# A change to a kernel

A Trainium2 kernel in raw Bass. Each change is traced through the code before it is run; then its result is given, and at the end why.

## The inputs

From the reference program:

~~~python
D_MODEL = 1024
BATCH = 1
SEQ = 512
DEPTH = 1
N_META = 16
BLOCK = 128
MLA_HEADS = 8
QK_NOPE = 64
QK_ROPE = 32
V_HEAD = 64
Q_LORA = 256
KV_LORA = 128
ROPE_THETA = 10000.0
MLA_WIDTH = MLA_HEADS * V_HEAD
CONV_CH = 512
CONV_K = 31
CONV_WIDTH = CONV_CH
MIX_WIDTH = MLA_WIDTH + CONV_WIDTH
IN_COLS = 2 * CONV_CH + Q_LORA + KV_LORA + QK_ROPE
N_KEYS = 128
N_EXPERTS = N_KEYS * N_KEYS
PEER_HEADS = 8
PEER_DK = 128
PEER_DK_HALF = PEER_DK // 2
PEER_TOPK = 16
PEER_CHUNK = 128
NORM_EPS = 1e-6
N_HEADS = 16
HEAD_DIM = 64
ATTN_WIDTH = N_HEADS * HEAD_DIM
KV_LATENT = 128
IDX_HEADS = 8
IDX_DIM = 64
TOPK_MAX = 256
Q_BLOCK = 128
RNN_WIDTH = 1024
RNN_BLOCKS = 16
RNN_BLOCK_DIM = RNN_WIDTH // RNN_BLOCKS
CONV_WIDTH_2 = 4
LRU_C = 8.0
SPLITS = (ATTN_WIDTH, KV_LATENT, IDX_HEADS * IDX_DIM, IDX_DIM, IDX_HEADS, ATTN_WIDTH, RNN_WIDTH, RNN_WIDTH, 2 * D_MODEL)
IN_WIDTH = sum(SPLITS)
_drawn_inputs = setup_inputs
def setup_inputs(seed=0):
    out = dict(first_inputs(seed))
    for name, value in second_inputs(seed + 1).items():
        if name != "x":
            out[name + "_2"] = value
    return out
def setup_inputs(seed=0):
    import zlib
    import numpy as np
    out = dict(_drawn_inputs(seed))
    spreads = {}
    factors = {'g_q': 3.404,
     'g_conv_ln': 2.803,
     'b_conv_ln': 3.157,
     'g_out_attn': 3.22,
     'g_out_conv': 3.092,
     'g_ffn_norm': 5.393,
     'norm_gain_2': 3.874,
     'b_merge_2': 28.15,
     'kv_norm_gain_2': 8.0,
     'idx_ln_gain_2': 5.772,
     'idx_ln_bias_2': 6.702,
     'conv_b_2': 7.345,
     'b_rg_a_2': 64.0,
     'b_rg_x_2': 64.0,
     'final_norm_gain_2': 31.141}
    for name, (base, spread) in spreads.items():
        noise = np.random.default_rng([zlib.crc32(name.encode()), seed]).standard_normal(out[name].shape)
        drawn = base * np.exp(spread * noise) if base else spread * noise
        out[name] = __import__('jax').numpy.asarray(drawn.astype(out[name].dtype))
    for name, factor in factors.items():
        out[name] = (out[name] * factor).astype(out[name].dtype)
    return out
~~~

## The kernel

This version passes the check below. Parts that the changes do not touch are left out, as marked.

~~~python
from contextlib import ExitStack
import numpy as np
import concourse.bass as bass
from concourse import mybir
F32 = mybir.dt.float32
F32R = mybir.dt.float32r
BF16 = mybir.dt.bfloat16
U32 = mybir.dt.uint32
ALU = mybir.AluOpType
ACT = mybir.ActivationFunctionType
AX = mybir.AxisListType
D = 1024
META = 16
S = 512
T = META + S
KT = D // 128
# ... lines 17 to 31 left out
SPILLED = 9
# ... lines 33 to 37 left out
FETCH = 128
# ... lines 39 to 46 left out
SC = 1.0 / (96.0 ** 0.5)
W_IN, W_OUT, W_Q, W_SPILL, W_EXP = 0, 12, 20, 28, 28 + 8 * SPILLED
# ... lines 49 to 84 left out
class Signal:
    def __init__(self, sem, step=1):
        self.sem, self.step = sem, step
        self.count, self.counts, self.planned = 0, {}, False
    def tell(self, *events):
        self.count += self.step
        for event in events:
            self.counts[event] = self.count
        return self.sem, self.step
    def at(self, *event):
        event = event[0] if len(event) == 1 else event
        return self.sem, self.counts[event] if self.planned else 1
class Plan:
    def step(self, *args, **kwargs):
        return self
    wait_ge = then_inc = dma_start = matmul = transpose = activation = copy = mul = sqrt = memset = step
    tensor_tensor = tensor_scalar = scalar_tensor_tensor = tensor_tensor_scan = tensor_reduce = step
    tensor_copy = reciprocal = max = max_index = match_replace = indirect_dma_start = step
def build_program(nc, hT, wstream, gains, consts, trig, w_uq, w_ukv, keys, w_uk, w_uv, w_rg, u_rows, v_rows, out):
    gdram = nc.dram_tensor("g_scratch", (128, BLOCKS, 128, 32), F32, kind="Internal").ap()
    adram = nc.dram_tensor("a_scratch", (128, SPILLED * 8, REST), F32, kind="Internal").ap()
    ctx = ExitStack()
    signals = []
    def signal(name, step=1):
        s = Signal(ctx.enter_context(nc.semaphore(name)), step)
        signals.append(s)
        return s
    def sb(stack, name, shape, dt=F32):
        return stack.enter_context(nc.sbuf_tensor(name, shape, dt))
    banks = [ctx.enter_context(nc.psum_tensor(f"bank{i}", [128, 512], F32)) for i in range(4)]
    wide = [ctx.enter_context(nc.psum_tensor(f"wide{i}", [128, 1024], F32)) for i in range(2)]
    h = sb(ctx, "h", [128, KT, T])
    X = ExitStack()
# ... lines 118 to 124 stand in the diff
    wl = [sb(ctx, f"wl{i}", [128, 1024], F32R) for i in range(NSPLIT)]
    gn = sb(ctx, "gn", [128, NG])
    cst = sb(ctx, "cst", [128, 1024])
# ... lines 128 to 147 left out
    A = ExitStack()
    trg = sb(A, "trg", [128, T])
    uq = sb(A, "uq", [128, 2048])
    ukv = sb(A, "ukv", [128, 1024])
    cq = sb(A, "cq", [128, 3, T])
    cqn = sb(A, "cqn", [128, 3, T])
    kr = sb(A, "kr", [128, T])
    hc = sb(A, "hc", [128, 4, PADC + T])
    vt = sb(A, "vt", [128, 5, 512])
    kTh = [sb(A, f"kTh{i}", [128, T]) for i in range(2)]
    qTh = [sb(A, f"qTh{i}", [128, 512]) for i in range(2)]
    Pb = [sb(A, f"P{i}", [128, T]) for i in range(4)]
    PTb = [sb(A, f"PT{i}", [128, 640]) for i in range(3)]
    mx = [sb(A, f"mx{i}", [128, 4]) for i in range(6)]
    attn = sb(A, "attn", [128, 4, 512])
    co = sb(A, "co", [128, 4, 512])
# ... lines 164 to 170 stand in the diff
    iota_psum = wide[1][:, 0:128]
    eidx = diag[:, 0, :].bitcast(U32)
    egate, eact, eweight = diag[:, 1, :], diag[:, 2, :], diag[:, 3, :]
# ... lines 174 to 210 left out
    E = ExitStack()
    mixed = sb(E, "mixed", [128, 8, 512])
    ckvT = sb(E, "ckvT", [128, 512])
    ckv = sb(E, "ckv", [128, 4, 128])
    dt_ = [sb(E, f"dt{i}", [128, 128 * (i + 1)]) for i in range(1, 4)]
    uv = sb(E, "uv", [128, 16, 64])
    R = ExitStack()
# ... lines 218 to 220 left out
    rg = sb(R, "rg", [128, 2, 8, 128])
# ... lines 222 to 233 left out
    G = ExitStack()
    qT = sb(G, "qT", [128, 8, 512])
    qlr = [sb(G, f"ql{i}", [128, 512]) for i in range(2)]
    ga = sb(G, "ga", [128, 8, 512])
    ma = sb(G, "ma", [128, 8, 512])
    uk = sb(G, "uk", [128, 8, 128])
# ... lines 240 to 246 left out
    halves = [wide[i // 2][:, 512 * (i % 2):512 * (i % 2) + 512] for i in range(4)]
# ... lines 248 to 258 left out
    gemm = signal("gemm")
# ... lines 260 to 268 left out
    v_mm, v_made = signal("v_mm"), signal("v_made")
    qk_mm, qk_act, qk_dve = signal("qk_mm"), signal("qk_act"), signal("qk_dve")
    scored, row_max, softened, recip, normed = (signal(x) for x in ("scored", "row_max", "softened", "recip", "normed"))
    turned, turned_out, valued, out_scaled = (signal(x) for x in ("turned", "turned_out", "valued", "out_scaled"))
# ... lines 273 to 290 left out
    late_out = signal("late_out")
    lat_mm, lat_q, lat_p, lat_max, lat_soft = (signal(x) for x in ("lat_mm", "lat_q", "lat_p", "lat_max", "lat_soft"))
# ... lines 293 to 299 stand in the diff
    EXPERTS = list(expert_steps())
    U_STEPS = [(n, i) for what, n, i in EXPERTS if what == "U"]
    U_AT = {ni: j for j, ni in enumerate(U_STEPS)}
# ... lines 303 to 305 left out
    rb_oc = cqn[:, 0, :]
    PICKS = fetch_picks()
# ... lines 308 to 313 stand in the diff
    def on_vector(n):
        return n < 2 or W_EXP + 10 <= n < W_IDX and n % 2 == 1
# ... lines 316 to 323 left out
        at, taps = {}, []
# ... lines 325 to 341 left out
    def tensor(pe):
        tile = [0]
        bank_freed = {}
        def take(bank, *freed):
            for s, event in bank_freed.get(bank, ()):
                pe.wait_ge(*s.at(event))
            bank_freed[bank] = freed
# ... lines 349 to 355 left out
        def passes(o, s, xh, xl, a, b, x_ready, ks, shift, *told):
# ... lines 357 to 365 left out
            m.then_inc(*gemm.tell(*told))
# ... lines 367 to 376 left out
        def ones_sums(src, n, bank, col, first, name, rows=128, last=False):
            tts = token_tiles(n)
            for j, (a, m) in enumerate(tts):
                mm = pe.matmul(bank[0:m, col + j:col + j + 1], src[0:rows, a:a + m], ones[0:rows, 0:1],
                               start=first and j == 0, stop=last, skip_group_check=True)
            mm.then_inc(*sums.tell(name))
        def broadcast(name, n, bank):
            for j, (a, m) in enumerate(token_tiles(n)):
                pe.wait_ge(*spread.at(name, j))
                mm = pe.matmul(bank[:, a:a + m], ones[0:m, :], diag[0:m, j, 0:m], start=True, stop=True)
            mm.then_inc(*bcast.tell(name))
# ... lines 388 to 394 left out
        def first_products():
            bs = [[next_bank(("in", i, j), (z_out, ("in", i, j))) for j in range(2)] for i in range(2)]
            for i, k in [(0, 0)] + [(i, k + 1 - i) for k in range(KT - 1) for i in range(2)] + [(1, KT - 1)]:
# ... lines 398 to 405 left out
                for j, (a, b) in enumerate(CH):
# ... lines 407 to 410 left out
                    if k == KT - 1:
                        m.then_inc(*gemm.tell(("in", i, j), *([("tile", i)] if j else [])))
# ... lines 413 to 431 left out
        def project_q(hd, bank=banks[2], key=2):
            take(key, (qk_act, ("q", hd)), (qk_dve, ("qv", hd)))
            for k in range(2):
# ... lines 435 to 455 stand in the diff
                da, db = max(a, d0), min(b, cols)
                mm = pe.matmul(wb[:, da:db], identb[:, :], cmaskb[:, da - d0:db - d0], start=False, stop=True,
                               skip_group_check=True)
            mm.then_inc(*scored.tell(n))
        def turn(n):
            qt = UNITS[n][1]
            P = Pb[n % 4]
            pe.wait_ge(*normed.at(n))
            take(0, (turned_out, n))
            pe.transpose(wide[0][0:META, 640:768], P[:, 0:META], ident)
            for i in range(qt + 1):
                mm = pe.transpose(banks[0][:, i * 128:i * 128 + 128], P[:, META + i * 128:META + i * 128 + 128], ident)
# ... lines 468 to 484 stand in the diff
                take("wide1", (latent_norm, 1))
                broadcast("q", T, wide[1])
            if c == 2:
                project_q(0, wide[0], "wide0")
                project_k(0, 0, wide[1], "wide1")
# ... lines 490 to 494 left out
            if c == 0:
                pe.wait_ge(*mean.at("kv", 1))
                take("wide0", (latent_norm, 2))
                broadcast("kv", T, wide[0])
            if c == 1:
                pe.wait_ge(*ld_uq.at("uq"))
                pe.wait_ge(*ld_ukv.at("ukv"))
# ... lines 502 to 510 stand in the diff
            for k in range(31):
                pe.wait_ge(*tap_w.at(k))
                pe.matmul(banks[1][:, :], cd[k % ND][:, :], hc[:, 3, k:k + 512], start=k == 0,
                          stop=k == 30).then_inc(*tap_mm.tell(k))
                yield
        def conv_norms(n):
            if n == 23:
# ... lines 518 to 520 left out
                for c in range(4):
                    mm = pe.matmul(banks[1][:, :], inv512[:, :], co[:, c, :], start=c == 0, stop=c == 3)
                mm.then_inc(*conv_mean.tell("mean"))
# ... lines 524 to 529 left out
            if n == 31:
                pe.wait_ge(*mean.at("ln", 0))
                broadcast("ln", 512, banks[1])
        conv_mms = conv_taps()
        for n in range(len(UNITS) + 4):
            if 1 < n < len(UNITS):
                scores(n)
            if n > 0:
# ... lines 538 to 553 stand in the diff
        def half_out(half, m, x_ready):
            n = W_OUT + 4 * half + m // 2
            if m % 2 == 0:
                pe.wait_ge(*w_hi.at(n))
                pe.wait_ge(*w_lo.at(n))
            bank = next_bank(("out", half, m), (h_added, ("out", 1, m)) if half else (out_scaled, m))
            passes(bank[:, :], n % NSPLIT, XH, XL, 0, 512, x_ready, range(4 * half, 4 * half + 4),
# ... lines 561 to 565 left out
        for m in range(8):
            half_out(0, m, attention_ready if m == 0 else None)
            if m == 0:
# ... lines 569 to 573 left out
                pe.wait_ge(*turned_out.at(31))
# ... lines 575 to 606 left out
        def route(tt):
            q0 = tt * 128
            for half in range(2):
# ... lines 610 to 618 left out
                for i in range(4):
                    hd = half * 4 + i
                    for p in range(2):
                        mm = pe.matmul(wide[0][:, p * 512 + i * 128:p * 512 + i * 128 + 128],
                                       qp[64 * p:64 * p + 64, hd, q0:q0 + 128], ky[64 * p:64 * p + 64, hd, :],
                                       start=True, stop=True, skip_group_check=True)
                mm.then_inc(*key_mm.tell((tt, half)))
# ... lines 626 to 633 left out
            for i in range(3):
                mm = pe.transpose(bank[:, i * 128:i * 128 + 128], ijg[:, i, :], ident)
            mm.then_inc(*ijg_mm.tell(tt))
        def scatter(t0):
            for q in range(t0 // 4, t0 // 4 + 2):
                bank = next_bank(("scat", q), (scat_out, q))
                for i in range(4):
                    pe.wait_ge(*hot_gate.at(4 * q + i))
                    mm = pe.matmul(bank[:, i * 128:i * 128 + 128], hots[q % 4][1][:, i, :], hots[q % 4][0][:, i, :],
# ... lines 643 to 654 left out
        for what, n, i in EXPERTS:
# ... lines 656 to 658 left out
            else:
                product(WTH[n % 2], WTL[n % 2], *weighted(("V", n, i), (h_added, ("V", n, i))),
                        x_ready=wt_ready(n) if i == 0 else None)
                if (n, i) == (N_GROUPS - 2, 6):
                    pe.wait_ge(*row_sum_out.at("sbuf"))
                    pe.wait_ge(*picked.at("u", 127))
                    for k in range(KT):
                        mm = pe.transpose(wide[0][:, k * 128:k * 128 + 128], xtok[:, k, :], ident)
# ... lines 667 to 681 left out
        bank = next_bank("wx", (idx_out, ("wx",)))
        pe.wait_ge(*idx_step.at("w"))
        for j in range(4):
            mm = pe.matmul(bank[:, j * 8:j * 8 + 8], tmp[0][64:96, j * 128:j * 128 + 128], ident[64:96, 64:72],
                           start=True, stop=True, skip_group_check=True)
        mm.then_inc(*idx_mm.tell("wx"))
        bank = next_bank("mean", (idx_step, "centred"))
# ... lines 689 to 691 left out
        pe.wait_ge(*scaled.at("two", 7))
# ... lines 693 to 700 left out
        def latent_keys():
# ... lines 702 to 710 left out
            for j in range(4):
                mm = pe.transpose(bank[:, j * 128:j * 128 + 128], ckvT[:, j * 128:j * 128 + 128], ident)
            mm.then_inc(*idx_mm.tell("ckv_t"))
# ... lines 714 to 717 left out
        for pair in range(4):
# ... lines 719 to 733 left out
        pe.wait_ge(*ld_rg.at("rg"))
# ... lines 735 to 748 left out
        for what in ("q", "ga", "ma"):
            for m in range(8):
                product(XH, XL, *full((what, m), (late_out, (what, m))))
# ... lines 752 to 766 stand in the diff
            if qt == 0:
# ... lines 768 to 774 stand in the diff
            pe.wait_ge(*lat_norm.at(n))
            if n > 1:
                pe.wait_ge(*lat_turned.at(n - 2))
            for i in range(qt + 1):
                mm = pe.transpose(TB[n % 2][:, i * 128:i * 128 + 128], eP[n % 6][:, i * 128:i * 128 + 128], ident)
            mm.then_inc(*lat_mm.tell(("t", n)))
        def values2(n):
# ... lines 782 to 786 left out
            for i in range(qt + 1):
                mm = pe.matmul(o, ckv[:, i, :], ePT[n % 3][:, i * 128:i * 128 + 128], start=i == 0, stop=i == qt,
                               skip_group_check=True)
            mm.then_inc(*lat_mm.tell(("v", n)))
        def out_head(hd):
# ... lines 792 to 797 stand in the diff
            pe.matmul(PAIR[b0:b0 + 64, :], uv[:, hd, :], tmp[hd % 2][:, 0:512], start=True, stop=True,
                      skip_group_check=True).then_inc(*lat_mm.tell(("o", hd)))
        latent_q(0)
        for n in range(len(UNITS2) + 7):
            if n < len(UNITS2):
# ... lines 803 to 810 stand in the diff
                out_head(UNITS2[n - 6][0] - 1)
                out_head(UNITS2[n - 6][0])
        bank_freed.update({0: [(lat_p, 62)], 1: [(lat_p, 63)], 2: [(lat_o, 15)], 3: [(lat_gated, 7)]})
# ... lines 814 to 854 left out
    def scalar(act):
        tile = [0]
        def split_hi(n):
# ... lines 858 to 860 left out
            if n >= NSPLIT:
                act.wait_ge(*gemm.at("tile", n - NSPLIT))
            act.copy(wh[n % NSPLIT][:, :], wraw[n % NRAW][:, :]).then_inc(*w_hi.tell(n))
# ... lines 864 to 874 left out
        def to_rb(name, n, bank):
            act.wait_ge(*bcast.at(name))
            act.copy((rb_oc if name == "oc" else rb)[:, 0:n], bank[:, 0:n]).then_inc(*rb_ready.tell(name))
# ... lines 878 to 901 left out
        act.copy(identb[:, :], ident).then_inc(*consts_made.tell("identb"))
        act.copy(cmaskb[:, :], cmask).then_inc(*consts_made.tell("cmaskb"))
        act.mul(inv512[:, :], ones, 1.0 / 512.0).then_inc(*consts_made.tell("inv512"))
        act.mul(inv64[:, :], ones, 1.0 / 64.0).then_inc(*consts_made.tell("inv64"))
# ... lines 906 to 919 left out
        def tap_weights(n):
            for k in range(weights[0], min(weights[0] + n, 31)):
                if k >= ND:
                    act.wait_ge(*tap_mm.at(k - ND))
                act.mul(cd[k % ND][:, :], ident, g("conv_w", 3 * 31 + k)).then_inc(*tap_w.tell(k))
                weights[0] += 1
        def conv_evict():
            act.wait_ge(*tap_mm.at(30))
# ... lines 928 to 942 stand in the diff
            if n > 3:
                act.wait_ge(*turned.at(n - 4))
            act.activation(Pb[n % 4][:, 0:cols], wide[n % 2][:, 0:cols], ACT.Exp, bias=mx[n % 6][:, 0:1],
                           accum_out=mx[n % 6][:, 1:2]).then_inc(*softened.tell(n))
        def turn(n):
            cols = 128 * (UNITS[n][1] + 1)
            act.wait_ge(*turned.at(n))
            if n > 2:
                act.wait_ge(*valued.at(n - 3))
            act.copy(PTb[n % 3][0:META, 512:640], wide[0][0:META, 640:768])
            act.copy(PTb[n % 3][:, 0:cols], banks[0][:, 0:cols]).then_inc(*turned_out.tell(n))
        for c in range(4):
            stream()
            if c == 3:
                tap_weights(2)
            stream()
            if c == 2:
                project_q(0, wide[0])
                project_k(0, 0, wide[1])
            for j, (a, b) in enumerate(CH):
                u = tmp[(2 * c + 1) % 3]
                act.wait_ge(*gate_in.at(("u", c, j)))
# ... lines 965 to 970 stand in the diff
            if c == 1:
                for i in range(5):
                    m = META if i == 0 else 128
                    act.wait_ge(*v_mm.at(i))
                    act.copy(vt[0:m, i, :], bank_of["v", i][0:m, :]).then_inc(*v_made.tell(i))
# ... lines 976 to 994 left out
        act.wait_ge(*gemm.at("tile", W_OUT - 1))
        for n in range(len(UNITS) + 4):
            if 0 <= n - 3 < len(UNITS):
                turn(n - 3)
            if n < len(UNITS):
# ... lines 1000 to 1010 stand in the diff
            if n - 4 in (7, 15, 23, 31):
                pair = (n - 4) // 8
                act.wait_ge(*valued.at(n - 4))
                scaled_hi(XH[:, pair, 0:512], banks[3][:, :], g("g_oa", pair), "oa", pair)
                if pair == 0:
                    act.wait_ge(*latent_norm.at(2))
                if pair > 1:
                    act.wait_ge(*added.at("oa", pair - 1))
# ... lines 1019 to 1030 left out
        for c in range(4):
            act.wait_ge(*scaled.at("oc", c))
            act.copy(XH[:, 4 + c, 0:512], co[:, c, :]).then_inc(*x_hi.tell(("oc", c)))
# ... lines 1034 to 1053 left out
        for k in range(KT):
            act.wait_ge(*scaled.at("ffn", k))
            act.copy(XH[:, k, FETCH:S], tmps[k % 5][:, FETCH:S]).then_inc(*x_hi.tell(("ffn", k)))
# ... lines 1057 to 1059 left out
        act.wait_ge(*gemm.at("out", 1, 7))
        act.copy(xtok, wide[0][:, :].rearrange("p (k d) -> p k d", k=KT)).then_inc(*xtok_out.tell("sbuf"))
        act.copy(iota_psum, iota).then_inc(*iota_out.tell("psum"))
# ... lines 1063 to 1109 left out
        for half in range(2):
# ... lines 1111 to 1187 left out
        act.copy(ckvT[:, :], bank_of[("ckv",)][:, :]).then_inc(*idx_out.tell(("ckv",)))
        for n, (j, qt) in enumerate(HEAD_PAIRS):
# ... lines 1190 to 1205 left out
        def branch_in(c):
            stream()
            act.wait_ge(*gemm.at("xr", c))
            if c > 1:
                act.wait_ge(*branch_conv.at(c - 2, 3))
            act.copy(xrs[c % 2][:, 3:515], bank_of["xr", c][:, :]).then_inc(*branch_x.tell(c))
# ... lines 1212 to 1217 left out
        for c in range(8):
# ... lines 1219 to 1230 left out
            act.wait_ge(*gemm.at("gr", c))
# ... lines 1232 to 1234 left out
            if c < 7:
                stream()
                act.wait_ge(*gemm.at("mg", c))
# ... lines 1238 to 1248 left out
            act.copy(hgh[:, c, :], gr_[:, 0:512]).then_inc(*hg_hi.tell(c))
        for m in range(7, 8):
            stream()
            act.wait_ge(*gemm.at("mg", m))
# ... lines 1253 to 1256 left out
        for m in range(8):
            stream()
            act.wait_ge(*gemm.at("q", m))
            act.copy(qT[:, m, :], bank_of["q", m][:, :]).then_inc(*late_out.tell(("q", m)))
        act.wait_ge(*masked.at(3))
        for m in range(8):
            stream()
            act.wait_ge(*gemm.at("ga", m))
            act.activation(ga[:, m, :], bank_of["ga", m][:, :], ACT.Silu).then_inc(*late_out.tell(("ga", m)))
        for m in range(8):
            stream()
# ... lines 1268 to 1278 stand in the diff
                cols = 128 * (UNITS2[n - 3][1] + 1)
                act.wait_ge(*lat_mm.at("t", n - 3))
                if n > 5:
                    act.wait_ge(*lat_mm.at("v", n - 6))
                act.copy(ePT[(n - 3) % 3][:, 0:cols],
                         halves[(n - 3) % 2][:, 0:cols]).then_inc(*lat_turned.tell(n - 3))
            if n < len(UNITS2):
                hd, qt = UNITS2[n]
                cols = 128 * (qt + 1)
# ... lines 1288 to 1295 stand in the diff
                if hd > 1:
                    act.wait_ge(*lat_mm.at("o", hd - 2))
                act.copy(tmp[hd % 2][:, 0:512], (halves[3], banks[2])[hd % 2][:, :]).then_inc(*lat_o.tell(hd))
            if 0 <= n - 6 < len(UNITS2) and UNITS2[n - 6][1] == 3 and UNITS2[n - 6][0] % 2:
                c = UNITS2[n - 6][0] // 2
                act.wait_ge(*lat_gated.at(c))
                act.copy(XH[:, c, 0:512], tmp[2][:, 0:512]).then_inc(*x_hi.tell(("og", c)))
        for m in range(8):
            stream()
        act.wait_ge(*gemm.at("ya", 7))
        for m in range(8):
            act.wait_ge(*mixed_step.at("mix", m))
            act.copy(XH[:, m, 0:512], mixed[:, m, :]).then_inc(*x_hi.tell(("mix", m)))
# ... lines 1309 to 1321 left out
    def vector(dve):
        def statistic(name, n, bank, col, size, slot, after=None):
# ... lines 1324 to 1344 left out
        def diagonals(name, n, slot, after=None):
# ... lines 1346 to 1373 left out
        def evict(i):
            for j, (a, b) in enumerate(CH):
                dve.wait_ge(*gemm.at("in", i, j))
# ... lines 1377 to 1384 left out
        for j, (a, b) in enumerate(CH):
            u, v = tmp[(2 + 2 * j) % 3], tmp[(3 + 2 * j) % 3]
            dve.wait_ge(*gemm.at("in", 3, j))
            dve.wait_ge(*(rope_step.at("kr", 0) if j else x_lo_dve.at("in", 7)))
# ... lines 1389 to 1396 left out
            dve.tensor_tensor(kr[64:96, a:b], kr[64:96, a:b], u[64:96, a:b],
                              ALU.add).then_inc(*rope_step.tell(("kr", j)))
        statistic("q", T, wide[0], 0, 256, 2, after=("in", 4))
        statistic("kv", T, wide[0], 0, 128, 3)
        def taps(slot):
            for c, k in CONV_DVE.get(slot, ()):
# ... lines 1403 to 1409 left out
                    continue
                dve.wait_ge(*tap_dve.at(c, k - 1))
# ... lines 1412 to 1421 stand in the diff
                                     ALU.mult).then_inc(*qk_dve.tell(("qu", hd)))
            dve.scalar_tensor_tensor(v, bank[96:128, 0:512], SC, trg[96:128, META:T], ALU.mult,
                                     ALU.mult).then_inc(*qk_dve.tell(("qv", hd)))
            dve.wait_ge(*qk_dve.at("qv", hd))
            dve.tensor_tensor(qb[64:96, :], u, v, ALU.add).then_inc(*qk_dve.tell(("q", hd)))
# ... lines 1427 to 1435 stand in the diff
            if n > 5:
                dve.wait_ge(*normed.at(n - 6))
            dve.tensor_reduce(mx[n % 6][:, 0:1], wide[n % 2][:, 0:cols], AX.X, ALU.max,
                              negate=True).then_inc(*row_max.tell(n))
        def normalize(n):
            cols = META + 128 * (UNITS[n][1] + 1)
# ... lines 1442 to 1447 left out
            dve.tensor_scalar(P[:, 0:cols], P[:, 0:cols], m[:, 2:3], None, ALU.mult).then_inc(*normed.tell(n))
        for c in range(4):
# ... lines 1450 to 1456 left out
            for j, (a, b) in enumerate(CH):
                dve.wait_ge(*gemm.at("a", c, j))
# ... lines 1459 to 1468 left out
            for j, (a, b) in enumerate(CH):
                dve.wait_ge(*gemm.at("b", c, j))
# ... lines 1471 to 1474 left out
                dve.tensor_tensor(hc[:, c, PADC + a:PADC + b], v[:, a:b], u[:, a:b],
                                  ALU.mult).then_inc(*conv_in.tell((c, j)))
# ... lines 1477 to 1482 stand in the diff
                soften(1)
                normalize(0)
        def conv_norms(n):
            if n in (23, 24):
                dve.wait_ge(*conv_mean.at("mean"))
                for c in ((0, 1), (2, 3))[n - 23]:
                    dve.tensor_tensor(co[:, c, :], co[:, c, :], banks[1][:, :],
# ... lines 1490 to 1502 left out
        for n in range(len(UNITS) + 4):
            if n < len(UNITS):
# ... lines 1505 to 1515 stand in the diff
                pair = (n - 4) // 8
                dve.wait_ge(*squared.at("oa", pair))
                scaled_lo(XL[:, pair, 0:512], banks[3][:, :], g("g_oa", pair), XH[:, pair, 0:512], pair, "oa")
                if pair in (1, 2):
                    add_square(cq[:, 0, 0:512], cq[:, 2, 0:512], "oa", pair)
            conv_norms(n)
        def evict_scaled(m):
            u = tmp[m % 3][:, 0:512]
            dve.wait_ge(*gemm.at("out", 0, m))
# ... lines 1525 to 1551 left out
        for m in range(8):
# ... lines 1553 to 1556 left out
            dve.wait_ge(*gemm.at("out", 1, m))
# ... lines 1558 to 1563 left out
        for k in range(KT):
# ... lines 1565 to 1571 left out
            dve.wait_ge(*gemm.at("qp", k))
            dve.tensor_tensor(qp[:, k, :], bank_of["qp", k][:, :], rb[:, 0:512], ALU.mult).then_inc(*qp_made.tell(k))
            if k % 3 == 1:
                dve.wait_ge(*x_hi.at("ffn", k))
                minus_high(XL[:, k, FETCH:S], tmps[k % 5][:, FETCH:S],
                           XH[:, k, FETCH:S]).then_inc(*x_lo_dve.tell(("ffn", k)))
        dve.tensor_scalar(code[:, 0, :], iota[:, 0:16], 1.0, 128.0, ALU.add, ALU.mult).then_inc(*routed.tell("code 0"))
        dve.tensor_scalar(code[:, 1, :], iota[:, 0:16], 128.0, None, ALU.mult).then_inc(*routed.tell("code"))
        def route(tt):
            for half in range(2):
                units = [(wide[0][:, 512 * p + i * 128:512 * p + i * 128 + 128], 2 * (half * 4 + i) + p)
                         for i in range(4) for p in range(2)]
                yield
                dve.wait_ge(*key_mm.at((tt, half)))
# ... lines 1586 to 1840 left out
        for n, (j, qt) in enumerate(HEAD_PAIRS):
# ... lines 1842 to 1857 left out
        for qt in range(1, 4):
# ... lines 1859 to 1941 left out
        for qt in range(1, 4):
# ... lines 1943 to 1950 left out
        for n in range(len(UNITS2) + 7):
            if n < len(UNITS2):
                hd, qt = UNITS2[n]
                slope = float(np.exp2(np.float32(-8.0 * (hd + 1) / 16)))
                cols = 128 * (qt + 1)
# ... lines 1956 to 1963 left out
            if 0 <= n - 1 < len(UNITS2):
                cols = 128 * (UNITS2[n - 1][1] + 1)
# ... lines 1966 to 2105 left out
    def sync(sp):
# ... lines 2107 to 2185 left out
        sp.dma_start(uv[:, :, :], w_uv).then_inc(*ld_uv.tell("uv"))
        sp.dma_start(rg[:, :, :, :], w_rg).then_inc(*ld_rg.tell("rg"))
        stream(6 + 24 + 8)
        sp.wait_ge(*masked.at(3))
        sp.dma_start(uk[:, :, :], w_uk).then_inc(*ld_uk.tell("uk"))
# ... lines 2191 to 2194 left out
        sp.wait_ge(*st_out.at(KT - 1))
# ... lines 2196 to 2229 left out
def layouts(a):
# ... lines 2231 to 2252 left out
    parts.append(xr[0:1])
    for c in range(8):
        parts += [xr[c + 1:c + 2], gr[c:c + 1]] + ([mg[8 + c:9 + c]] if c < 7 else [])
    parts += [mg[15:16], rp]
    parts += [_tiles(q), _tiles(ga), mg[:8], _tiles(a["w_attn_proj_2"][0]), _tiles(a["w_out_2"][0])]
# ... lines 2258 to 2263 stand in the diff
    rg = zeros(128, 2, 8, 128)
    for i, n in enumerate(("w_rg_a_2", "w_rg_x_2")):
        w = a[n][0].reshape(8, 2, 64, 64).transpose(1, 2, 0, 3)
        rg[0:64, i, :, 0:64] = w[0]
        rg[64:128, i, :, 64:128] = w[1]
# ... lines 2269 to 2278 left out
    cols = []
    for name, n in GAINS:
        if name == "conv_w":
            cols.append(a["conv_w"][0].reshape(31, 4, 128).transpose(2, 1, 0).reshape(128, 124))
        elif name == "conv_w2":
            cols.append(a["conv_w_2"][0].reshape(4, 8, 128).transpose(2, 1, 0).reshape(128, 32))
        else:
            cols.append(_cols(gv[name]))
# ... lines 2287 to 2293 stand in the diff
    from concourse.bass_utils import run_bass_kernel_spmd as _run
    a = {k: np.asarray(v) for k, v in inputs.items()}
    arrays = {k: np.ascontiguousarray(v) for k, v in layouts(a).items()}
    nc = _bacc.Bacc("TRN2", target_bir_lowering=False, num_devices=1)
    args = {k: nc.dram_tensor(f"in_{k}", v.shape, F32, kind="ExternalInput").ap() for k, v in arrays.items()}
# ... lines 2299 to 2303 left out
~~~

## The check

Each version is built for the chip and then run in the instruction-level simulator with its race detector on. The run must end, and the outputs must be finite and agree with the reference within bounds. A version can fail by a data race, a semaphore race, a deadlock, NaN or inf, wrong values, a read of memory that it has not written, or a refusal by the build. The simulator fills memory that was never written with NaN and refuses most reads of bytes that still belong to an earlier tile.

## Change 1, to the kernel above

~~~diff
--- before.py
+++ after.py
@@ -118,7 +118,8 @@
     XH = sb(X, "XH", [128, KT, T], F32R)
     XL = sb(X, "XL", [128, KT, T], F32R)
     X.close()
-    xtok = sb(ctx, "xtok", [128, KT, T])[:, :, 0:FETCH]
+    below_XH = sb(ctx, "below_XH", [128, KT, T])
+    xtok = below_XH[:, :, 0:FETCH]
     below_XL = sb(ctx, "below_XL", [128, KT, T])
     wraw = [sb(ctx, f"wraw{i}", [128, 1024]) for i in range(NRAW)]
     wh = [sb(ctx, f"wh{i}", [128, 1024], F32R) for i in range(NSPLIT)]
@@ -164,7 +165,8 @@
     pq = sb(A, "pq", [128, 2, 512])
     cd = [sb(A, f"cd{i}", [128, 128]) for i in range(ND)]
     acc0 = attn[:, :, :].rearrange("p i t -> p (i t)")[:, 0:T]
-    ukv_v = ukv[:, :].rearrange("p (h e) -> p h e", h=8)[:, :, 64:128]
+    kTh += [below_XH[:, 4, :], below_XH[:, 5, :]]
+    qTh += [below_XH[:, 6, 0:512], below_XH[:, 7, 0:512]]
     A.close()
     P = ExitStack()
     fetched = [sb(P, f"fetched{i}", [128, D]) for i in range(NEARLY)]
@@ -293,7 +295,7 @@
     lat_recip, lat_norm, lat_turned, lat_o, lat_gated = (
         signal(x) for x in ("lat_recip", "lat_norm", "lat_turned", "lat_o", "lat_gated"))
     mixed_step = signal("mixed_step")
-    UNITS = [(hd, qt) for hd in range(8) for qt in range(4)]
+    UNITS = [(2 * pair + p, qt) for pair in range(4) for qt in range(4) for p in range(2)]
     UNITS2 = [(hd, qt) for hd in range(16) for qt in range(4)]
     HEAD_PAIRS = [(2 * pair + p, qt) for pair in range(4) for qt in range(1, 4) for p in range(2)]
     RELUED = [tmp[1], tmp[2], sq[0], rb, tmp[0]]
@@ -308,6 +310,8 @@
     PICKS_AT = fetch_schedule()
     ROWS = [what for what in PICKS if what[0] in ("u", "v")]
     SPILL_STEPS = [j for j, (n, i) in enumerate(U_STEPS) if ORDER[n] < SPILLED]
+    def qlr_of(hd):
+        return qT[:, hd // 2 - 1 + hd % 2, :] if hd // 2 % 2 else qlr[hd % 2][:, :]
     def hots_at(t0):
         q = t0 // 4
         return list(range(q if q == 0 else q + 2, min(q + 4, REST // 4)))
@@ -435,21 +439,21 @@
                 mm = pe.matmul(bank[:, 0:512], uq[:, hd * 256 + k * 128:hd * 256 + k * 128 + 128], cqn[:, k, META:T],
                                start=k == 0, stop=k == 1)
             mm.then_inc(*qk_mm.tell(("q", hd)))
-        def project_k(hd, half, bank=banks[2], key=2):
+        def project_k(pair, half, bank=banks[2], key=2):
             a, b = CH[half]
-            take(key, (qk_act, ("k", hd, half)))
-            pe.matmul(bank[0:64, 0:b - a], ukv[:, hd * 128:hd * 128 + 64], cqn[:, 2, a:b], start=True,
-                      stop=True).then_inc(*qk_mm.tell(("k", hd, half)))
+            take(key, (qk_act, ("k", pair, half)))
+            pe.matmul(bank[:, 0:b - a], ukv[:, pair * 128:pair * 128 + 128], cqn[:, 2, a:b], start=True,
+                      stop=True).then_inc(*qk_mm.tell(("k", pair, half)))
         def scores(n):
             hd, qt = UNITS[n]
             cols, d0 = META + 128 * (qt + 1), META + 128 * qt
-            wb, qb, kb = wide[n % 2], qTh[hd % 2], kTh[hd % 2]
+            wb, qb, kb = wide[n % 2], qTh[hd % 4], kTh[hd % 4]
             take(f"wide{n % 2}", (softened, n))
             if qt == 0:
                 pe.wait_ge(*qk_act.at("q", hd))
                 pe.wait_ge(*qk_dve.at("q", hd))
                 pe.wait_ge(*qk_dve.at("kr", hd))
-                pe.wait_ge(*qk_act.at("k", hd, 1))
+                pe.wait_ge(*qk_act.at("k", hd // 2, 1))
             for a, b in [(0, min(cols, 512))] + ([(512, cols)] if cols > 512 else []):
                 pe.matmul(wb[:, a:b], qb[0:96, qt * 128:qt * 128 + 128], kb[0:96, a:b], start=True, stop=False,
                           skip_group_check=True)
@@ -468,17 +472,20 @@
             mm.then_inc(*turned.tell(n))
         def values(n):
             hd, qt = UNITS[n]
-            pt, b0 = PTb[n % 3], 64 * (hd % 2)
-            if hd % 2 == 0 and qt == 0:
+            if qt == 0:
                 take(3, (squared, ("oa", hd // 2)), (x_lo_dve, ("oa", hd // 2)))
-            pe.wait_ge(*turned_out.at(n))
-            o = banks[3][b0:b0 + 64, qt * 128:qt * 128 + 128]
-            pe.matmul(o, vt[0:META, 0, hd * 64:hd * 64 + 64], pt[0:META, 512:640], start=True, stop=False,
-                      skip_group_check=True)
-            for i in range(qt + 1):
-                mm = pe.matmul(o, vt[:, 1 + i, hd * 64:hd * 64 + 64], pt[:, i * 128:i * 128 + 128], start=False,
-                               stop=i == qt, skip_group_check=True)
-            mm.then_inc(*valued.tell(n))
+            pe.wait_ge(*turned_out.at(n + 1))
+            units = [(vt[:, :, (hd + p) * 64:(hd + p) * 64 + 64], PTb[(n + p) % 3],
+                      banks[3][64 * p:64 * p + 64, qt * 128:qt * 128 + 128]) for p in range(2)]
+            for v, pt, o in units:
+                pe.matmul(o, v[0:META, 0, :], pt[0:META, 512:640], start=True, stop=False, skip_group_check=True)
+            for i in range(qt):
+                for v, pt, o in units:
+                    pe.matmul(o, v[:, 1 + i, :], pt[:, i * 128:i * 128 + 128], start=False, stop=False,
+                              skip_group_check=True)
+            for p, (v, pt, o) in enumerate(units):
+                pe.matmul(o, v[:, 1 + qt, :], pt[:, qt * 128:qt * 128 + 128], start=False, stop=True,
+                          skip_group_check=True).then_inc(*valued.tell(n + p))
         for c in range(4):
             product(XH, XL, *halves_of(("a", c), (gate_in, ("v", c))))
             if c == 0:
@@ -502,9 +509,10 @@
                 pe.wait_ge(*latent_norm.at(2))
                 for i, (a, m) in enumerate([(0, META)] + [(META + 128 * i, 128) for i in range(4)]):
                     bank = next_bank(("v", i), (v_made, i))
-                    pe.matmul(bank[0:m, :], cqn[:, 2, a:a + m], ukv_v, start=True, stop=True).then_inc(*v_mm.tell(i))
+                    pe.matmul(bank[0:m, :], cqn[:, 2, a:a + m], ukv[:, 512:1024], start=True, stop=True).then_inc(*v_mm.tell(i))
             if c == 2:
                 project_k(0, 1, wide[1], "wide1")
+                project_q(1, wide[0], "wide0")
         def conv_taps():
             take(1, (conv_out, 3))
             pe.wait_ge(*conv_in.at(3, 1))
@@ -538,16 +546,16 @@
                 next(conv_mms, None)
             if 0 <= n - 3 < len(UNITS):
                 turn(n - 3)
-            if n < len(UNITS) and UNITS[n][0] + 1 < 8:
-                hd, qt = UNITS[n]
-                if qt == 0:
-                    project_q(hd + 1)
-                elif qt < 3:
-                    project_k(hd + 1, qt - 1)
-            if 0 <= n - 4 < len(UNITS):
-                if n == 4:
+            if n < 24:
+                pair, step = n // 8 + 1, n % 8
+                if step in (0, 2):
+                    project_q(2 * pair + step // 2)
+                elif step in (4, 5):
+                    project_k(pair, step - 4)
+            if n > 4 and n % 2:
+                if n == 5:
                     pe.wait_ge(*v_made.at(4))
-                values(n - 4)
+                values(n - 5)
             if n < 16:
                 next(conv_mms, None)
             conv_norms(n)
@@ -752,15 +760,17 @@
         for b in range(4):
             take(b)
         LQ, SB, TB, OB, PAIR = halves[2], banks[0:2], halves[0:2], [halves[3], banks[2]], banks[3]
-        def latent_q(hd):
-            b0 = 64 * (hd % 2)
-            if hd == 0:
+        def latent_q(pair):
+            if pair == 0:
                 pe.wait_ge(*ld_uk.at("uk"))
                 pe.wait_ge(*idx_step.at("ckvn"))
             else:
-                pe.wait_ge(*lat_q.at(hd - 1))
-            pe.matmul(LQ, uk[b0:b0 + 64, hd // 2, :], qT[b0:b0 + 64, hd // 2, :], start=True,
-                      stop=True).then_inc(*lat_mm.tell(("q", hd)))
+                pe.wait_ge(*lat_q.at(2 * pair - 1))
+            if pair > 2:
+                pe.wait_ge(*lat_gated.at(pair - 3))
+            for p, bank in enumerate((LQ, PAIR)):
+                pe.matmul(bank[:, :], uk[64 * p:64 * p + 64, pair, :], qT[64 * p:64 * p + 64, pair, :], start=True,
+                          stop=True).then_inc(*lat_mm.tell(("q", 2 * pair + p)))
         def scores2(n):
             hd, qt = UNITS2[n]
             cols = 128 * (qt + 1)
@@ -768,7 +778,7 @@
                 pe.wait_ge(*lat_q.at(hd))
             if n > 1:
                 pe.wait_ge(*lat_p.at(n - 2))
-            pe.matmul(SB[n % 2][:, 0:cols], qlr[hd % 2][:, qt * 128:qt * 128 + 128], ckvT[:, 0:cols], start=True,
+            pe.matmul(SB[n % 2][:, 0:cols], qlr_of(hd)[:, qt * 128:qt * 128 + 128], ckvT[:, 0:cols], start=True,
                       stop=True).then_inc(*lat_mm.tell(("s", n)))
         def turn2(n):
             qt = UNITS2[n][1]
@@ -792,6 +802,8 @@
             b0 = 64 * (hd % 2)
             if hd % 2 == 0 and hd > 1:
                 pe.wait_ge(*lat_gated.at(hd // 2 - 1))
+            if hd % 2 == 0 and hd < 12:
+                pe.wait_ge(*lat_q.at(hd + 5))
             if hd == 0:
                 pe.wait_ge(*ld_uv.at("uv"))
             pe.wait_ge(*lat_o.at(hd))
@@ -803,8 +815,8 @@
                 scores2(n)
             if 0 <= n - 3 < len(UNITS2):
                 turn2(n - 3)
-            if n < len(UNITS2) and UNITS2[n][1] == 1 and UNITS2[n][0] + 1 < 16:
-                latent_q(UNITS2[n][0] + 1)
+            if n % 8 == 2 and n < 56:
+                latent_q(n // 8 + 1)
             if 0 <= n - 4 < len(UNITS2):
                 values2(n - 4)
             if 0 <= n - 6 < len(UNITS2) and UNITS2[n - 6][1] == 3 and UNITS2[n - 6][0] % 2:
@@ -928,15 +940,16 @@
             act.activation(co[:, 3, :], banks[1][:, :], ACT.Identity, bias=g("conv_b", 3)).then_inc(*conv_out.tell(3))
         def project_q(hd, bank):
             act.wait_ge(*qk_mm.at("q", hd))
-            if hd > 1:
-                act.wait_ge(*scored.at(4 * hd - 5))
-            act.mul(qTh[hd % 2][0:64, :], bank[0:64, 0:512], SC).then_inc(*qk_act.tell(("q", hd)))
-        def project_k(hd, half, bank):
+            if hd > 3:
+                act.wait_ge(*scored.at(8 * (hd // 2) - 9))
+            act.mul(qTh[hd % 4][0:64, :], bank[0:64, 0:512], SC).then_inc(*qk_act.tell(("q", hd)))
+        def project_k(pair, half, bank):
             a, b = CH[half]
-            act.wait_ge(*qk_mm.at("k", hd, half))
-            if hd > 1:
-                act.wait_ge(*scored.at(4 * hd - 5))
-            act.copy(kTh[hd % 2][0:64, a:b], bank[0:64, 0:b - a]).then_inc(*qk_act.tell(("k", hd, half)))
+            act.wait_ge(*qk_mm.at("k", pair, half))
+            if pair > 1:
+                act.wait_ge(*scored.at(8 * pair - 9))
+            act.copy(kTh[2 * pair % 4][0:64, a:b], bank[0:64, 0:b - a])
+            act.copy(kTh[2 * pair % 4 + 1][0:64, a:b], bank[64:128, 0:b - a]).then_inc(*qk_act.tell(("k", pair, half)))
         def soften(n):
             cols = META + 128 * (UNITS[n][1] + 1)
             act.wait_ge(*row_max.at(n))
@@ -965,6 +978,7 @@
                 act.activation(u[:, a:b], u[:, a:b], ACT.Sigmoid).then_inc(*gate_sig.tell((c, j)))
             if c == 2:
                 project_k(0, 1, wide[1])
+                project_q(1, wide[0])
             if c == 3:
                 soften(0)
                 soften(1)
@@ -1000,11 +1014,11 @@
                 hd, qt = UNITS[n]
                 if n > 1:
                     soften(n)
-                if hd + 1 < 8:
-                    if qt == 0:
-                        project_q(hd + 1, banks[2])
-                    elif qt < 3:
-                        project_k(hd + 1, qt - 1, banks[2])
+                pair, step = n // 8 + 1, n % 8
+                if pair < 4 and step in (0, 2):
+                    project_q(2 * pair + step // 2, banks[2])
+                elif pair < 4 and step in (4, 5):
+                    project_k(pair, step - 4, banks[2])
             tap_weights(2)
             if n == 16:
                 conv_evict()
@@ -1268,11 +1282,12 @@
             act.wait_ge(*gemm.at("ma", m))
             act.activation(ma[:, m, :], bank_of["ma", m][:, :], ACT.Sigmoid,
                            bias=g("b_merge", m)).then_inc(*late_out.tell(("ma", m)))
-        def latent_q(hd):
-            act.wait_ge(*lat_mm.at("q", hd))
-            if hd > 1:
-                act.wait_ge(*lat_mm.at("s", 4 * hd - 5))
-            act.mul(qlr[hd % 2][:, :], halves[2], 0.125).then_inc(*lat_q.tell(hd))
+        def latent_q(pair):
+            act.wait_ge(*lat_mm.at("q", 2 * pair + 1))
+            if pair > 1:
+                act.wait_ge(*lat_mm.at("s", 8 * pair - 9))
+            for p, bank in enumerate((halves[2], banks[3][:, :])):
+                act.mul(qlr_of(2 * pair + p), bank, 0.125).then_inc(*lat_q.tell(2 * pair + p))
         latent_q(0)
         for n in range(len(UNITS2) + 7):
             if 0 <= n - 3 < len(UNITS2):
@@ -1288,8 +1303,8 @@
                 act.wait_ge(*lat_max.at(n))
                 act.activation(eP[n % 6][:, 0:cols], eP[n % 6][:, 0:cols], ACT.Exp, bias=emx[n % 6][:, 0:1],
                                accum_out=emx[n % 6][:, 1:2]).then_inc(*lat_soft.tell(n))
-                if qt == 1 and hd + 1 < 16:
-                    latent_q(hd + 1)
+                if n % 8 == 2 and n < 56:
+                    latent_q(n // 8 + 1)
             if 0 <= n - 4 < len(UNITS2) and UNITS2[n - 4][1] == 3:
                 hd = UNITS2[n - 4][0]
                 act.wait_ge(*lat_mm.at("v", n - 4))
@@ -1412,10 +1427,10 @@
                 dve.scalar_tensor_tensor(co[:, c, :], x, w, co[:, c, :], ALU.mult, ALU.add).then_inc(
                     *tap_dve.tell((c, k), *(["end"] if (c, k) == (2, 30) else [])))
         def project_q(hd, bank):
-            u, v, qb = pq[64:96, 0, :], pq[64:96, 1, :], qTh[hd % 2]
+            u, v, qb = pq[64:96, 0, :], pq[64:96, 1, :], qTh[hd % 4]
             dve.wait_ge(*qk_mm.at("q", hd))
-            if hd > 1:
-                dve.wait_ge(*scored.at(4 * hd - 5))
+            if hd > 3:
+                dve.wait_ge(*scored.at(8 * (hd // 2) - 9))
             if hd > 0:
                 dve.wait_ge(*qk_dve.at("q", hd - 1))
             dve.scalar_tensor_tensor(u, bank[64:96, 0:512], SC, trg[64:96, META:T], ALU.mult,
@@ -1427,9 +1442,9 @@
         def copy_kr(hd):
             if hd == 0:
                 dve.wait_ge(*rope_step.at("kr", 1))
-            if hd > 1:
-                dve.wait_ge(*scored.at(4 * hd - 5))
-            dve.tensor_copy(kTh[hd % 2][64:96, :], kr[64:96, :]).then_inc(*qk_dve.tell(("kr", hd)))
+            if hd > 3:
+                dve.wait_ge(*scored.at(8 * (hd // 2) - 9))
+            dve.tensor_copy(kTh[hd % 4][64:96, :], kr[64:96, :]).then_inc(*qk_dve.tell(("kr", hd)))
         def soften(n):
             cols = META + 128 * (UNITS[n][1] + 1)
             dve.wait_ge(*scored.at(n))
@@ -1477,6 +1492,8 @@
             if c == 2:
                 project_q(0, wide[0])
                 copy_kr(0)
+                project_q(1, wide[0])
+                copy_kr(1)
             taps(("end", c))
             if c == 3:
                 soften(0)
@@ -1505,11 +1522,13 @@
                 hd, qt = UNITS[n]
                 if n > 1:
                     soften(n)
-                if hd + 1 < 8:
-                    if qt == 0:
-                        project_q(hd + 1, banks[2])
-                    elif qt == 1:
-                        copy_kr(hd + 1)
+                pair, step = n // 8 + 1, n % 8
+                if pair < 4 and step in (0, 2):
+                    if n == 0:
+                        dve.wait_ge(*gemm.at("tile", W_OUT - 1))
+                    project_q(2 * pair + step // 2, banks[2])
+                elif pair < 4 and step in (4, 5):
+                    copy_kr(2 * pair + step - 4)
             if 1 < n <= len(UNITS):
                 normalize(n - 1)
             if n - 4 in (7, 15, 23, 31):
@@ -2258,6 +2277,7 @@
     wstream = np.concatenate(parts, 0)
     uq = a["w_uq"][0].reshape(2, 128, 8, 96)
     uq = np.concatenate([uq, uq[..., 80:96], uq[..., 64:80]], -1).transpose(1, 2, 0, 3).reshape(128, 2048)
+    ukv = a["w_ukv"][0].reshape(128, 8, 2, 64).transpose(0, 2, 1, 3).reshape(128, 1024)
     keys = a["peer_keys"][0].transpose(1, 3, 0, 2).reshape(128, 8, 128)
     uk = a["w_uk_2"][0].reshape(8, 2, 128, 64).transpose(1, 3, 0, 2).reshape(128, 8, 128)
     uv = a["w_uv_2"][0].transpose(1, 0, 2)
@@ -2287,7 +2307,7 @@
     c, t = _constants()
     return {
         "hT": hT, "wstream": wstream, "gains": np.concatenate(cols, 1), "consts": c, "trig": t, "w_uq": uq,
-        "u_rows": a["peer_u"][0], "v_rows": a["peer_v"][0], "w_ukv": a["w_ukv"][0], "keys": keys, "w_uk": uk, "w_uv": uv, "w_rg": rg,
+        "u_rows": a["peer_u"][0], "v_rows": a["peer_v"][0], "w_ukv": ukv, "keys": keys, "w_uk": uk, "w_uv": uv, "w_rg": rg,
     }
 def kernel(**inputs):
     import concourse.bacc as _bacc
~~~

### Trace

1. Hunks in order.
- `below_XH` is named; `xtok` stays its columns 0:128.
- `kTh[2], kTh[3]` become `below_XH[:, 4, :]`, `[:, 5, :]`; `qTh[2], qTh[3]` become `[:, 6, 0:512]`, `[:, 7, 0:512]`; `ukv_v` goes.
- `UNITS`: n = 8·pair + 2·qt + p.
- `qlr_of(hd)`: odd pairs use `qT` slots, even pairs `qlr`.
- PE `project_k` writes 128 partitions per pair; `scores` uses `hd % 4`.
- PE `values` handles n and n+1 in `banks[3]`.
- V matmul reads `ukv[:, 512:1024]`; `project_q(1, wide[0])` added at c == 2.
- PE loop rescheduled; `values(n - 5)` on odd n.
- PE `latent_q(pair)` writes `halves[2]` and `banks[3]`; `out_head` gains a `lat_q` wait; called at n % 8 == 2.
- ACT, DVE: matching calls, `scored.at(8*pair - 9)`, a `gemm` wait on DVE.
- Host `ukv` permuted.

2. Host layout. `reshape(128, 8, 2, 64).transpose(0, 2, 1, 3)` puts K of head h at 64h and V at 512 + 64h. `ukv[:, pair*128:pair*128+128]` holds heads 2·pair (output partitions 0:64) and 2·pair+1 (64:128). The V columns keep the old (h, e) order. Indices agree.

3. Aliasing. `X.close()` precedes `below_XH`, so by the name it lies on the bytes of `XH`. Slots 4..7 are now written during attention. Do they clash with accesses under the name `XH`? The last input-projection read is signalled by `gemm.at("tile", W_OUT - 1)`. ACT waits for it before its loop; DVE waits at n == 0 before `project_q(2)`, and `copy_kr(2)` comes later in its queue. Attention writes only `XH[:, pair, 0:512]`, slots 0..3. `XH[:, 4 + c]` is rewritten by `act.copy(XH[:, 4 + c, 0:512], co[:, c, :])` after the ACT loop, where `soften(31)` waited `row_max(31)`, itself after `scored(31)`, the last read of `qTh[3]`/`kTh[3]`. Closed by those waits.

4. Who writes before the first read under the new name? `scores` reads `qb[0:96]`, `kb[0:96, 0:cols]`. ACT writes q 0:64, DVE q 64:96; ACT writes k 0:64 over both CH halves, DVE `copy_kr` 64:96 over all T. Every read byte is written first. `xtok` is fully rewritten by `act.copy(xtok, wide[0]...)` before use. The k transposes read `xtok` only after that.

5. Slot reuse. Pair 2 (heads 4, 5) overwrites slots 0, 1 after `scored(7)`, the last unit of pair 0; pair 3 waits `scored(15)`. Both are the final reader units. `qk_act("k", pair, 1)` sits on the second copy; the ScalarE queue is in order per the Trainium skill, PSUM page, and the first copy is the earlier instruction, so both heads and the `take` release are covered.

6. `act.copy(kTh[..][0:64], bank[64:128])` reads PSUM partitions 64:128 into SBUF 0:64, both quadrant-aligned, one input. The NCC_IBIR297 rule concerns SBUF inputs of two-input VectorE ops, not this. Whether ScalarE may shift partitions by 64, the Trainium skill does not say; this stays an open risk.

7. Prologue at c == 2. PE: q(0) on wide0, k(0,0) on wide1, then k(0,1), q(1) with `take("wide0")` waiting `qk_act(q,0)` and `qk_dve(qv,0)`. ACT issues q(0), k(0,0), sigmoids, k(0,1), q(1). DVE issues q(0), kr(0), q(1), kr(1) after its "b" part of c = 2. Cycle question: ACT's q(1) needs PE's q(1), which needs DVE's qv(0), which follows `conv_in(2, j)`, which needs sigmoids issued before ACT's q(1). No loop. DVE's q(1) blocks until PE passes k(0,1), needing ACT k(0,0), early. `scores(0)` then takes wide0 after q(1)'s readers, `scores(1)` needs head 1, all present. The placement of `scores(0..1)` is left out.

8. Attention loop. PE n=0: q(2) in bank 2, readers wait the `gemm` tile already issued. n=2: q(3) waits the readers of q(2). n=4: k(1,0) waits DVE `qv(3)` from DVE n=2; n=5 k(1,1). n=8: `scores(8)` needs kr(2) (DVE n=4), k(1,1) (ACT n=5); n=9 needs kr(3) (DVE n=5). Last: pair 3 at n=16..21, used from n=24.
`values(n-5)`: n=5 gives units 0, 1 and waits `turned_out(1)`, made at ACT n=4. n=35 gives 30, 31. ACT `turn(m)` at iteration m+3 waits `valued(m-3)`: turn(3) at ACT n=6 needs valued(0) from PE n=5; turn(4) needs valued(1), PE n=5; turn(5) at n=8 needs valued(2), PE n=7. PE n=7 `values(2)` needs `turned_out(3)` from ACT n=6, which needs turned(3), PE n=6. PE n=7 `turn(4)` needs `turned_out(3)` too. No cycle. `PTb` slots n%3 and (n+1)%3 are distinct and held until valued. `valued(7)` fires at PE n=11; ACT reads `banks[3]` at n=11; `values(8)` at n=13 takes bank 3 (called with even hd only). Consistent.

9. Interleaved groups in `banks[3]`. The two `start=True` matmuls target partitions 0:64 and 64:128. By the Trainium skill, PSUM page, a first matmul clears bits per bank and written quadrant, so the groups are independent. Both use rows from partition 0, so no row-tile conflict.

10. `qlr_of`. Pair 1 → `qT` 0, 1; pair 3 → 2, 3; pair 5 → 4, 5; pair 7 → 6, 7. Pair 1 overwrites `qT[:, 1]`, the input of its own matmuls. ACT first waits `lat_mm("q", 3)`, the second matmul; matmuls complete in order, so both reads are done. `qT[:, 0]` was read earlier. Pair 2 reads slot 2, written only by pair 3 later. Even pairs wait `lat_mm("s", 8*pair-9)`: pair 2 waits s(7), last read of `qlr[1]`. The ACT write of `qT` by `late_out` precedes PE's reads that ACT waited on.

11. `banks[3]` sharing. Out of pair c runs at PE n = 8c+13; `latent_q(p)` at n = 8p−6. PE order: q1 (2), q2 (10), o0 (13), q3 (18), o1 (21) … q7 (50), o5 (53). q3 waits `lat_gated(0)`; o0 waits `lat_q(5)`, the read of bank 3 by pair 2; o5 (hd 10) waits `lat_q(15)`; o6, o7 follow in PE order. q(p) waits `lat_q(2p-1)` for both banks. Cycle check: `lat_q(5)` is made at ACT n=10; `lat_gated(0)` needs o0 at n=13, before 18. `scores2(8)` needs `lat_q(2)` from ACT n=2. The first write of bank 3 by `latent_q(0)` follows `take(b)` for b in 0..3. The two latent matmuls use rows 0:64 and 64:128, different row tiles, but write different banks, `halves[2]` and `banks[3]`. `halves[2]` and `halves[3]` are separate banks. The DVE gating lines that read `PAIR` are left out; `lat_gated(c-1)` before each o remains.

12. Forecast. No fault follows from the printed lines. The riskiest new accesses are the writes into `below_XH` slots 4..7, closed by the waits of ACT and DVE on `gemm.at("tile", W_OUT - 1)`, and the sharing of `banks[3]` by `latent_q` and `out_head`, closed by `lat_gated.at(pair - 3)` in `latent_q` and `lat_q.at(hd + 5)` in `out_head`. The partition-shifting copy is the open point. A pass is expected.

Verdict before the run: it passes the check (chance of passing: 72 in 100).

### Result

The version failed with a data race.

~~~text
PsumBankConflict: PSUM bank conflict (core 0): PE WRITE(wide0) and the earlier Activation READ(wide0) both use PSUM bank 5, partitions 0-31, and nothing orders them: the earlier instruction is Activation instruction #90 and engine PE is only synchronized with Activation instructions through #88.
Prior Instruction I-18308 : ACT TensorCopy wait:S[turned]>=3 out=[dt.float32@PT2_set+512:[[640, 16], [1, 128]]] in=[dt.float32@wide0_set+640:[[1024, 16], [1, 128]]] 
Current Instruction I-864 :  PE Matmult out=[dt.float32@wide0_set+512:[[1024, 128], [1, 16]]] in=[dt.float32@kTh0_set+512:[[528, 96], [1, 16]], dt.float32@qTh0_set+384:[[512, 96], [1, 128]]] start_tensor_calc=True stop_tensor_calc=False tile_size=(128, 128) tile_position=(0, 0) 
~~~

## Trying a fix

ACT `turn(2)` (`turned`>=3) reads `wide0` columns 640:768, bank 5, while PE writes `wide0` columns 512:528. The operands (`kTh0` 512, `qTh0` 384) make that `scores(6)`: head 0, qt 3, cols 528. Its `take` waits for `softened(4)`, ACT iteration 4; the copy belongs to iteration 5. Formerly every qt 3 unit was odd and used `wide1`; the new `UNITS` puts 6, 14, 22, 30 on `wide0`. The same slip returns in PE `turn(3)` and `turn(4)`, which write bank 5 while unit 6's scores are being read. Waiting for `softened(6)` in `turn(3)` would deadlock, since ACT turns 3 first. So units with n % 8 == 3 need the META transpose in `wide1`, qt 3 scores need `turned_out(n - 4)`, and n % 8 == 4 needs `softened(n + 2)`.

~~~diff
--- before.py
+++ after.py
@@ -450,4 +450,6 @@
             wb, qb, kb = wide[n % 2], qTh[hd % 4], kTh[hd % 4]
             take(f"wide{n % 2}", (softened, n))
+            if qt == 3:
+                pe.wait_ge(*turned_out.at(n - 4))
             if qt == 0:
                 pe.wait_ge(*qk_act.at("q", hd))
@@ -467,5 +469,7 @@
             pe.wait_ge(*normed.at(n))
             take(0, (turned_out, n))
-            pe.transpose(wide[0][0:META, 640:768], P[:, 0:META], ident)
+            if n % 8 == 4:
+                pe.wait_ge(*softened.at(n + 2))
+            pe.transpose(wide[int(n % 8 == 3)][0:META, 640:768], P[:, 0:META], ident)
             for i in range(qt + 1):
                 mm = pe.transpose(banks[0][:, i * 128:i * 128 + 128], P[:, META + i * 128:META + i * 128 + 128], ident)
@@ -963,5 +967,5 @@
             if n > 2:
                 act.wait_ge(*valued.at(n - 3))
-            act.copy(PTb[n % 3][0:META, 512:640], wide[0][0:META, 640:768])
+            act.copy(PTb[n % 3][0:META, 512:640], wide[int(n % 8 == 3)][0:META, 640:768])
             act.copy(PTb[n % 3][:, 0:cols], banks[0][:, 0:cols]).then_inc(*turned_out.tell(n))
         for c in range(4):
~~~

`scores(6)` now follows `turned_out(2)` and `scores(7)` follows `turned_out(3)`; `turn(4)` follows `softened(6)`, and `turn(3)` finds bank 7 idle because unit 5 has 400 columns. Each wait looks back to an ACT iteration already reachable, so no cycle appears, and the last four turns stay in `wide0`. Risks are a left-out user of `wide1`'s upper bank and a later fault hidden so far, most likely in the latent part or the reused `below_XH` slots. Chance of passing: 70 in 100.

The patched version passed the check.

The run confirms that the patched version passes; it was not run on a chip. The patch cures the fault: the missing order and the changed META bank are both supplied, and the new `UNITS` stays. With it `scores(6)` cannot run ahead of ACT's `turn(2)`, nor `turn(4)` ahead of `softened(6)`; each pair shares bank 5, so both orders are needed. No hunk was tested alone.

## Why change 1 failed

The rule comes from the Trainium skill, PSUM page: two engines must be ordered per bank and quadrant, not per address. Before the change, scores never entered the second bank of `wide[0]`, so that bank stayed with `turn` and `take(0, ...)` sufficed. On a chip, an overlap in time raises a collision error and the read can return wrong data.

The trace in hindsight. Step 1 recorded "`UNITS`: n = 8·pair + 2·qt + p", and no later step ran `scores` against `wide[n % 2]` under the new order. Step 8 followed `turn`, `values` and the `PTb` slots for cycles and ended "Consistent", without asking whether `take(f"wide{n % 2}", (softened, n))` covered every user of `wide[0]`.

The printed code showed that it did not: `turn` took its META columns under `take(0, ...)`, a different key, and `scores` adds the span `(512, cols)` when `cols > 512`. Listing the units with qt = 3 was enough to see it.

Step 12's "No fault follows from the printed lines" is false. The partition-shifting copy of step 6 was not the reported fault, and the patched version passed with it in place; its behaviour on a chip is not run.

To carry over. When a change reorders work units whose PSUM tensor is picked by index parity, list which units now reach each bank of a two-bank tensor. Check them against every other user of that bank, by bank and quadrant rather than by columns.
